# Startup of the hybrid retention/short-conv kernel: modulation vectors, context normalisation, token statistics and load order reworked

A Trainium2 kernel in Tile, reviewed for correctness before it was run.

## The reference

~~~python
import jax, jax.numpy as jnp
from jax import lax
import numpy as np
D_MODEL = 1024
BATCH = 1
SEQ = 1024
DEPTH = 2
GRID_W = 64
CTX_LEN = 256
N_MIXERS = 2
RET_HEADS = 4
RET_QK_DIM = D_MODEL // RET_HEADS
RET_V_DIM = 2 * D_MODEL // RET_HEADS
RET_CHUNK = 128
DECAY_EXP_FWD = 5.0
DECAY_EXP_BWD = 5.5
ROPE_BASE = 10000.0
CONV_WIDTH = 3
FFN_HIDDEN = -(-8 * D_MODEL // (3 * 256)) * 256
N_RET_LAYERS = (DEPTH + N_MIXERS - 1) // N_MIXERS
N_CONV_LAYERS = DEPTH // N_MIXERS
EPS = 1e-6
kernel_name = "hybrid_retention_shortconv_dit"
def rms_norm(x, gain=None):
    xf = x.astype(jnp.float32)
    y = xf * lax.rsqrt(jnp.mean(xf * xf, axis=-1, keepdims=True) + EPS)
    if gain is not None:
        y = y * gain.astype(jnp.float32)
    return y.astype(x.dtype)
def ada_params(cond, w, b):
    return jnp.split(jax.nn.silu(cond) @ w + b, 6, axis=-1)
def modulate(x, shift, scale):
    return x * (1 + scale) + shift
def rope_1d(x, pos):
    n = x.shape[-1] // 2
    freqs = ROPE_BASE ** (-jnp.arange(n, dtype=jnp.float32) / n)
    ang = pos.astype(jnp.float32)[:, None] * freqs[None, :]
    cos, sin = jnp.cos(ang).astype(x.dtype), jnp.sin(ang).astype(x.dtype)
    x1, x2 = x[..., :n], x[..., n:]
    return jnp.concatenate([x1 * cos - x2 * sin, x1 * sin + x2 * cos], axis=-1)
def rope_2d(x, row, col):
    half = x.shape[-1] // 2
    return jnp.concatenate([rope_1d(x[..., :half], row), rope_1d(x[..., half:], col)], axis=-1)
def retention_log_decays():
    h = jnp.arange(RET_HEADS, dtype=jnp.float32)
    lg_f = jnp.log1p(-jnp.exp2(-DECAY_EXP_FWD - h))
    lg_b = jnp.log1p(-jnp.exp2(-DECAY_EXP_BWD - h))
    return lg_f, lg_b
def retention_chunk_scan(q, k, v, log_g, s0):
    bsz, nh, L, _ = q.shape
    dv = v.shape[-1]
    n_chunks = L // RET_CHUNK
    def to_chunks(t):
        return t.reshape(bsz, nh, n_chunks, RET_CHUNK, t.shape[-1]).transpose(2, 0, 1, 3, 4)
    idx = jnp.arange(RET_CHUNK, dtype=jnp.float32)
    diff = idx[:, None] - idx[None, :]
    decay_mat = jnp.where(diff[None] >= 0,
                          jnp.exp(jnp.maximum(diff, 0.0)[None] * log_g[:, None, None]), 0.0)
    q_dec = jnp.exp((idx[None, :] + 1.0) * log_g[:, None])[None, :, :, None]
    k_dec = jnp.exp((RET_CHUNK - 1.0 - idx[None, :]) * log_g[:, None])[None, :, :, None]
    chunk_dec = jnp.exp(RET_CHUNK * log_g)[None, :, None, None]
    def step(s, inp):
        qc, kc, vc = inp
        scores = jnp.einsum('bhid,bhjd->bhij', qc, kc) * decay_mat[None]
        intra = jnp.einsum('bhij,bhje->bhie', scores, vc)
        cross = jnp.einsum('bhid,bhde->bhie', qc * q_dec, s)
        s_new = s * chunk_dec + jnp.einsum('bhjd,bhje->bhde', kc * k_dec, vc)
        return s_new, intra + cross
    _, out = lax.scan(step, s0, (to_chunks(q), to_chunks(k), to_chunks(v)))
    return out.transpose(1, 2, 0, 3, 4).reshape(bsz, nh, L, dv)
def context_state(k, v, log_g, reverse):
    L = k.shape[2]
    j = jnp.arange(L, dtype=jnp.float32)
    dist = j if reverse else (L - 1.0) - j
    w = jnp.exp(dist[None, :] * log_g[:, None])
    return jnp.einsum('bhld,bhle->bhde', k * w[None, :, :, None], v)
def context_parallel(q, k, v, lg_f, lg_b):
    L = q.shape[2]
    idx = jnp.arange(L, dtype=jnp.float32)
    diff = idx[:, None] - idx[None, :]
    d_f = jnp.where(diff[None] >= 0, jnp.exp(jnp.maximum(diff, 0.0)[None] * lg_f[:, None, None]), 0.0)
    d_b = jnp.where(diff[None] <= 0, jnp.exp(jnp.maximum(-diff, 0.0)[None] * lg_b[:, None, None]), 0.0)
    scores = jnp.einsum('bhid,bhjd->bhij', q, k) * (d_f + d_b)[None]
    return jnp.einsum('bhij,bhje->bhie', scores, v)
def retention_output(o, g, w_o):
    bsz, nh, L, dv = o.shape
    o = o * lax.rsqrt(jnp.mean(o * o, axis=-1, keepdims=True) + EPS)
    o = o.transpose(0, 2, 1, 3).reshape(bsz, L, nh * dv).astype(g.dtype)
    return (jax.nn.silu(g) * o) @ w_o
def retention_mixer(ax, ac, w_qkvg, w_o, row, col, with_ctx_out):
    D = D_MODEL
    scale = RET_QK_DIM ** -0.5
    def heads(t, d):
        return t.reshape(t.shape[0], t.shape[1], RET_HEADS, d).transpose(0, 2, 1, 3).astype(jnp.float32)
    qx, kx, vx, gx = jnp.split(ax @ w_qkvg, [D, 2 * D, 4 * D], axis=-1)
    qx = rope_2d(heads(qx, RET_QK_DIM), row, col)
    kx = rope_2d(heads(kx, RET_QK_DIM), row, col) * scale
    vx = heads(vx, RET_V_DIM)
    if with_ctx_out:
        qc, kc, vc, gc = jnp.split(ac @ w_qkvg, [D, 2 * D, 4 * D], axis=-1)
    else:
        kc, vc = jnp.split(ac @ w_qkvg[:, D:4 * D], [D], axis=-1)
    kc = heads(kc, RET_QK_DIM) * scale
    vc = heads(vc, RET_V_DIM)
    lg_f, lg_b = retention_log_decays()
    s_f = context_state(kc, vc, lg_f, reverse=False)
    s_b = context_state(kc, vc, lg_b, reverse=True)
    o_f = retention_chunk_scan(qx, kx, vx, lg_f, s_f)
    o_b = jnp.flip(retention_chunk_scan(jnp.flip(qx, 2), jnp.flip(kx, 2), jnp.flip(vx, 2), lg_b, s_b), 2)
    yx = retention_output(o_f + o_b, gx, w_o)
    yc = None
    if with_ctx_out:
        yc = retention_output(context_parallel(heads(qc, RET_QK_DIM), kc, vc, lg_f, lg_b), gc, w_o)
    return yx, yc
def short_conv(u, w):
    return lax.conv_general_dilated(
        u, w[:, None, :].astype(u.dtype), window_strides=(1,),
        padding=[(CONV_WIDTH // 2, CONV_WIDTH // 2)],
        dimension_numbers=('NWC', 'WIO', 'NWC'), feature_group_count=u.shape[-1])
def conv_mixer(h, w_in, w_conv, w_out):
    b_gate, c_gate, xv = jnp.split(h @ w_in, 3, axis=-1)
    return (b_gate * short_conv(c_gate * xv, w_conv)) @ w_out
def swiglu(h, w1, w3, w2):
    return (jax.nn.silu(h @ w1) * (h @ w3)) @ w2
def setup_inputs(seed: int = 0) -> dict:
    key = jax.random.key(seed)
    ks = jax.random.split(key, 20)
    D, F = D_MODEL, FFN_HIDDEN
    nrm = jax.random.normal
    f32 = jnp.float32
    return {
        "x": nrm(ks[0], (BATCH, SEQ, D), f32),
        "c": nrm(ks[1], (BATCH, D), f32),
        "ctx": nrm(ks[2], (BATCH, CTX_LEN, D), f32),
        "c_ctx": nrm(ks[3], (D,), f32),
        "ada_w": nrm(ks[4], (DEPTH, D, 6 * D), f32) * (0.5 * D ** -0.5),
        "ada_b": nrm(ks[5], (DEPTH, 6 * D), f32) * 0.02,
        "norm_mix": 1.0 + 0.02 * nrm(ks[6], (DEPTH, D), f32),
        "norm_ffn": 1.0 + 0.02 * nrm(ks[7], (DEPTH, D), f32),
        "ret_w_qkvg": nrm(ks[8], (N_RET_LAYERS, D, 6 * D), f32) * D ** -0.5,
        "ret_w_o": nrm(ks[9], (N_RET_LAYERS, 2 * D, D), f32) * (2 * D) ** -0.5,
        "conv_w_in": nrm(ks[10], (N_CONV_LAYERS, D, 3 * D), f32) * D ** -0.5,
        "conv_w": nrm(ks[11], (N_CONV_LAYERS, CONV_WIDTH, D), f32) * CONV_WIDTH ** -0.5,
        "conv_w_out": nrm(ks[12], (N_CONV_LAYERS, D, D), f32) * D ** -0.5,
        "ffn_w1": nrm(ks[13], (DEPTH, D, F), f32) * D ** -0.5,
        "ffn_w3": nrm(ks[14], (DEPTH, D, F), f32) * D ** -0.5,
        "ffn_w2": nrm(ks[15], (DEPTH, F, D), f32) * F ** -0.5,
        "final_norm": 1.0 + 0.02 * nrm(ks[16], (D,), f32),
    }
def reference(x, c, ctx, c_ctx, ada_w, ada_b, norm_mix, norm_ffn, ret_w_qkvg, ret_w_o,
              conv_w_in, conv_w, conv_w_out, ffn_w1, ffn_w3, ffn_w2, final_norm):
    T = x.shape[1]
    rows = T // GRID_W
    row = jnp.repeat(jnp.arange(rows, dtype=jnp.int32), GRID_W)
    col = jnp.tile(jnp.arange(GRID_W, dtype=jnp.int32), rows)
    hx, hc = x, ctx
    for i in range(DEPTH):
        mixer = i % N_MIXERS
        ctx_needed = any(j % N_MIXERS == 0 for j in range(i + 1, DEPTH))
        sh1, sc1, g1, sh2, sc2, g2 = [t[:, None, :] for t in ada_params(c, ada_w[i], ada_b[i])]
        ax = modulate(rms_norm(hx, norm_mix[i]), sh1, sc1)
        if mixer == 0 or ctx_needed:
            csh1, csc1, cg1, csh2, csc2, cg2 = ada_params(c_ctx, ada_w[i], ada_b[i])
            ac = modulate(rms_norm(hc, norm_mix[i]), csh1, csc1)
        if mixer == 0:
            r = i // N_MIXERS
            yx, yc = retention_mixer(ax, ac, ret_w_qkvg[r], ret_w_o[r], row, col, ctx_needed)
        else:
            r = i // N_MIXERS
            yx = conv_mixer(ax, conv_w_in[r], conv_w[r], conv_w_out[r])
            yc = conv_mixer(ac, conv_w_in[r], conv_w[r], conv_w_out[r]) if ctx_needed else None
        hx = hx + g1 * yx
        fx = modulate(rms_norm(hx, norm_ffn[i]), sh2, sc2)
        hx = hx + g2 * swiglu(fx, ffn_w1[i], ffn_w3[i], ffn_w2[i])
        if ctx_needed:
            hc = hc + cg1 * yc
            fc = modulate(rms_norm(hc, norm_ffn[i]), csh2, csc2)
            hc = hc + cg2 * swiglu(fc, ffn_w1[i], ffn_w3[i], ffn_w2[i])
    return rms_norm(hx, final_norm)
_drawn_inputs = setup_inputs
def setup_inputs(seed=0):
    import zlib
    import numpy as np
    out = dict(_drawn_inputs(seed))
    spreads = {}
    factors = {'norm_mix': 3.885, 'norm_ffn': 6.457, 'final_norm': 2.85}
    for name, (base, spread) in spreads.items():
        noise = np.random.default_rng([zlib.crc32(name.encode()), seed]).standard_normal(out[name].shape)
        drawn = base * np.exp(spread * noise) if base else spread * noise
        out[name] = __import__('jax').numpy.asarray(drawn.astype(out[name].dtype))
    for name, factor in factors.items():
        out[name] = (out[name] * factor).astype(out[name].dtype)
    return out
~~~

## The kernel before

This version passed the check below.

Parts that the change does not touch are left out, as marked.

~~~python
from collections import deque
from contextlib import ExitStack
import numpy as np
import concourse.bass as bass
import concourse.tile as tile
from concourse import mybir
from concourse._compat import with_exitstack
from concourse.masks import make_identity
F32 = mybir.dt.float32
F32R = mybir.dt.float32r
I32 = mybir.dt.int32
AF = mybir.ActivationFunctionType
ALU = mybir.AluOpType
P = 128
D = 1024
T = 1024
CTX = 256
TB = 512
NTB = T // TB
KT = D // P
HEADS = 4
DK = 256
DV = 512
NCH = T // P
NCX = CTX // P
FH = 2816
FT = FH // P
EPS = 1e-6
OT = HEADS * DV // P
ADA = ((0, 2), (0, 4), (0, 3), (0, 5), (1, 1), (1, 0), (1, 2), (1, 4), (1, 3), (1, 5))
C_ADAB = 0
C_NMIX = 96
C_NFFN = 112
C_FIN = 128
C_CONV = 136
N_COLS = 160
N_UNITS = 38
N_EXTRA = 6
N_TILES = 12
W_AHEAD = 8
G_AHEAD = 3
ADA_EARLY = 42
ADA_AT = 36
@with_exitstack
def hybrid_kernel(ctx: ExitStack, tc: tile.TileContext, a: dict):
    nc = tc.nc
    const = ctx.enter_context(tc.tile_pool(name="const", bufs=1))
    up = ctx.enter_context(tc.tile_pool(name="up", bufs=N_UNITS))
    tp = ctx.enter_context(tc.tile_pool(name="tp", bufs=N_TILES))
    sm = ctx.enter_context(tc.tile_pool(name="sm", bufs=4))
    dr = ctx.enter_context(tc.tile_pool(name="dr", bufs=1, space=bass.MemoryType.DRAM))
    pp = ctx.enter_context(
        tc.tile_pool(name="pp", bufs=8, space=bass.MemoryType.PSUM, reuse_waits="tile")
    )
    def unit():
        return up.tile([P, 2, 512], F32R, tag="u", name="u")
    def raw():
        return up.tile([P, 1024], F32, tag="u", name="raw")
    def ttile():
        return tp.tile([P, 512], F32, tag="t", name="tt")
    first_phase = ExitStack()
    extra = {"e": first_phase.enter_context(tc.tile_pool(name="ep", bufs=N_EXTRA))}
    def raw2():
        return extra["e"].tile([P, 1024], F32, tag="e", name="raw2")
    def next_phase():
        first_phase.close()
        extra["l"] = ctx.enter_context(tc.tile_pool(name="lp", bufs=2 * N_EXTRA))
    def ttile2():
        return extra["l"].tile([P, 512], F32, tag="l", name="t2")
    def bank():
        return pp.tile([P, 512], F32, tag="p", name="ps")
    cols = const.tile([P, N_COLS], F32, name="cols")
    nc.sync.dma_start(cols, a["cols"])
    cc = const.tile([P, KT, 2], F32, name="cc")
    nc.sync.dma_start(cc, a["cc"])
    sc = const.tile([P, KT, 2], F32, name="sc")
    nc.scalar.activation(sc, cc, AF.Silu)
    ident = const.tile([P, P], F32, name="ident")
    make_identity(nc, ident)
    ones = const.tile([P, P], F32, name="ones")
    nc.vector.memset(ones, 1.0)
    hooks = deque()
    def nothing():
        pass
    def unit_done(n=1):
        for _ in range(n):
            if hooks:
                work = hooks.popleft()
                work()
                if work is nothing:
                    return
    def flush():
        while hooks:
            hooks.popleft()()
    def split(dst_hi, dst_lo, src, negative=False):
        if negative:
            nc.scalar.activation(dst_hi, src, AF.Copy, scale=-1.0)
            nc.vector.scalar_tensor_tensor(
                dst_lo, src, -1.0, dst_hi.bitcast(F32), op0=ALU.mult, op1=ALU.subtract
            )
        else:
            nc.scalar.copy(dst_hi, src)
            nc.vector.tensor_sub(dst_lo, src, dst_hi.bitcast(F32))
    def mm3(ps, w_hi, w_lo, x_hi, x_lo, first, last, group=True):
        kw = {} if group else {"skip_group_check": True}
        nc.tensor.matmul(ps, w_hi, x_lo, start=first, stop=False, **kw)
        nc.tensor.matmul(ps, w_lo, x_hi, start=False, stop=False, **kw)
        nc.tensor.matmul(ps, w_hi, x_hi, start=False, stop=last, **kw)
    def rsqrt(dst, v, n):
        s = sm.tile([P, 8], I32, tag="rs_i", name="rs_i")
        nc.vector.tensor_scalar(
            s[:, :n], v.bitcast(I32), 1, None, op0=ALU.logical_shift_right
        )
        nc.vector.tensor_scalar(
            dst.bitcast(I32), s[:, :n], -1, 1597463007, op0=ALU.mult, op1=ALU.add
        )
        for _ in range(3):
            u = sm.tile([P, 8], F32, tag="rs_u", name="rs_u")
            nc.vector.tensor_tensor(u[:, :n], dst, dst, op=ALU.mult)
            nc.vector.scalar_tensor_tensor(
                u[:, :n], u[:, :n], -0.5, v, op0=ALU.mult, op1=ALU.mult
            )
            nc.vector.scalar_tensor_tensor(
                dst, u[:, :n], 1.5, dst, op0=ALU.add, op1=ALU.mult
            )
    def to_scale(s, gain):
        nc.vector.scalar_tensor_tensor(s, s, 1.0, gain, op0=ALU.add, op1=ALU.mult)
    def ada_raw(b):
        out = []
        for half in range(2):
            r = raw()
            nc.sync.dma_start(r, a["ada_w"][b, :, half * 1024 : (half + 1) * 1024])
            out += [r[:, k * 256 : (k + 1) * 256] for k in range(4)]
        return out
    mods = {k: const.tile([P, KT], F32, name=f"ada_{k[0]}_{k[1]}") for k in ADA}
    gains = {(0, 4): C_NFFN, (1, 1): C_NMIX + 8, (1, 4): C_NFFN + 8}
    c_row = const.tile([P, D], F32, name="c_row")
    ada_w, ada_sums = {}, {}
    def ada_load(t):
        if t < ADA_EARLY:
            r = raw()
            ada_w[t] = [r[:, :512], r[:, 512:]]
            nc.sync.dma_start(r, a["ada_t"][t])
        elif t < len(ADA) * KT:
            ada_w[t] = [ttile2(), ttile2()]
            for e in range(2):
                nc.sync.dma_start(ada_w[t][e], a["ada_t"][t][:, e * 512 : (e + 1) * 512])
    def ada_start():
        nc.sync.dma_start(c_row, a["c_row"].to_broadcast([P, D]))
        nc.scalar.activation(c_row, c_row, AF.Silu)
        ada_load(0)
        ada_load(1)
    def ada_next():
        if not ada_w:
            return
        t = min(ada_w)
        if not ADA_EARLY - 2 <= t < ADA_EARLY:
            ada_load(t + 2)
        w = ada_w.pop(t)
        (i, n), ct = ADA[t // KT], t % KT
        if ct == 0:
            ada_sums[i, n] = sm.tile([P, 2, KT], F32, tag="ada", name="ada")
        sums = ada_sums[i, n]
        for e in range(2):
            k = slice(e * 512, (e + 1) * 512)
            nc.vector.scalar_tensor_tensor(
                w[e], w[e], 1.0, c_row[:, k], op0=ALU.mult, op1=ALU.mult,
                accum_out=sums[:, e, ct : ct + 1],
            )
        if ct == KT - 1:
            out = mods[i, n]
            o = C_ADAB + i * 48 + n * 8
            nc.vector.tensor_add(out, sums[:, 0], sums[:, 1])
            nc.vector.tensor_add(out, out, cols[:, o : o + KT])
            if (i, n) in gains:
                to_scale(out, cols[:, gains[i, n] : gains[i, n] + KT])
    def until(ready):
        while not ready():
            hooks.popleft()()
    def urgent(work):
        hooks.extendleft(reversed(work))
    def ada_both(i, chunk, mid=nothing):
        cps = bank()
        for half in range(2):
            ps = bank()
            for e in range(2):
                r = ada_raw(chunk * 4 + half * 2 + e)
                for kt in range(KT):
                    nc.tensor.matmul(
                        ps[:2, e * 256 : (e + 1) * 256], sc[:, kt], r[kt],
                        start=kt == 0, stop=kt == KT - 1,
                    )
            row = ttile()
            nc.scalar.copy(row[:2], ps[:2])
            if half == 0:
                mid()
            for n in range(4):
                c = half * 4 + n
                nc.tensor.transpose(
                    cps[:, 2 * c : 2 * c + 2], row[:2, n * P : (n + 1) * P], ident[:2, :2]
                )
        out = const.tile([P, KT, 2], F32, name=f"adab_{i}_{chunk}")
        o = C_ADAB + i * 48 + chunk * 8
        nc.vector.tensor_tensor(
            out, cps[:, : 2 * KT].rearrange("p (k v) -> p k v", v=2),
            cols[:, o : o + 8].unsqueeze(2).to_broadcast([P, KT, 2]), op=ALU.add,
        )
        return out
    def sq_add(acc, h, first, n=512, eng=nc.vector):
        if first:
            nc.scalar.activation(acc[:, :n], h, AF.Square)
        else:
            s = ttile()
            nc.scalar.activation(s[:, :n], h, AF.Square)
            eng.tensor_tensor(acc[:, :n], acc[:, :n], s[:, :n], op=ALU.add)
    def rstd(acc, nb, ps):
        for j in range(nb):
            nc.tensor.matmul(
                ps[:, j : j + 1], acc[:, j * P : (j + 1) * P], ones[:, 0:1],
                start=True, stop=True,
            )
        v = sm.tile([P, 8], F32, tag="rs_v", name="rs_v")
        nc.vector.tensor_scalar(
            v[:, :nb], ps[:, :nb], 1.0 / D, EPS, op0=ALU.mult, op1=ALU.add
        )
        y = sm.tile([P, 8], F32, tag="rs_y", name="rs_y")
        rsqrt(y[:, :nb], v[:, :nb], nb)
        return y
    def rstd_diag(acc, n):
        nb = n // P
        y = rstd(acc, nb, bank())
        dg = ttile()
        for j in range(nb):
            nc.vector.tensor_scalar(
                dg[:, j * P : (j + 1) * P], ident, y[:, j : j + 1], None, op0=ALU.mult
            )
        return dg
    def spread(dg, n):
        rb = bank()
        nc.tensor.matmul(rb[:, :n], ones, dg[:, :n], start=True, stop=True)
        return rb
    def grouped(steps, n):
        def run(i):
            for step in steps[i : i + n]:
                step()
        return [lambda i=i: run(i) for i in range(0, len(steps), n)]
    def in_parts(src):
        u = unit()
        split(u[:, 0], u[:, 1], src)
        return u
    S_X = {1: (0, 0), 2: (1, 0), 3: (1, 1)}
    S_ALL = range(1, 8)
    S_AHEAD = 4
# ... lines 254 to 257 left out
    def x_sums(xc, b, kt):
        x11, x12, x21, x22 = (b[kt + 4 * i, j] for i in range(2) for j in range(2))
        def step(n, dst, p, q):
            nc.vector.tensor_sub(dst, p, q)
            x_parts(xc, n, kt, dst)
        def seven():
            nc.vector.tensor_sub(x21, x21, x12)
# ... lines 265 to 271 left out
    S_BATCH = (1, 2, 5, 6, 7, 3, 4)
    def winograd(xc, blocks, alloc=raw, order=(0, 1), also=nothing, batch=0):
        seq = [(p, n) for n in S_BATCH for p in range(batch)]
        steady = len(seq)
        seq += [(batch, 2), (batch, 1)]
        for p in range(batch, len(blocks)):
            seq += [(p, 5), (p, 6), (p + 1, 2), (p, 7), (p + 1, 1), (p, 4), (p, 3)]
        seq = [(p, n) for p, n in seq if p < len(blocks)]
        raws, ws = {}, {}
        def load(p, j):
            if p < len(blocks):
                r = alloc()
                src = blocks[p][0]
                nc.sync.dma_start(r, src[:, j * 1024 : (j + 1) * 1024])
                if p < batch and j:
                    nc.gpsimd.dma_start(r[:, :512], src[:, 1536:], accum_op=ALU.add)
                raws[p] = [*raws.get(p, ()), r[:, :512], r[:, 512:]]
# ... lines 289 to 330 left out
    def winograd_products(xc, blocks, tail, seq, ws, weight, order, also, steady):
        banks, m = {}, {}
        for i, (p, n) in enumerate(seq):
            consume = blocks[p][1]
            if i == len(seq) - tail[0]:
                tail[1]()
            until(lambda: i in ws and len(xc[n]) == 4)
            weight(i + S_AHEAD)
            first = n in (1, 2, 5)
            where = p, {2: "b", 5: "c", 3: "c"}.get(n, "a")
            if first:
                banks[where] = bank()
            ps, w = banks[where], ws.pop(i)
            for kt in range(4):
                c = slice(kt * P, (kt + 1) * P)
                x = xc[n][kt]
                mm3(
                    ps, w[:, 0, c], w[:, 1, c], x[:, 0], x[:, 1],
                    first and kt == 0, kt == 3, False,
                )
            two, one = (2, 1) if i >= steady else (1, 2)
            if n in (two, 6, 7):
                m[p, n] = ttile()
                nc.scalar.copy(m[p, n], ps)
            if n == one:
                t = m.pop((p, two))
                nc.vector.tensor_add(t, t, ps)
                consume(0, order[0], t, True)
            if n == 7:
                t = m.pop((p, 7))
                nc.vector.tensor_add(t, t, banks[p, "c"])
                consume(1, order[1], t, True)
            if n == 4:
                consume(1, order[0], ps, False)
            if n == 3:
                t = m.pop((p, 6))
                nc.vector.tensor_add(t, t, ps)
                consume(0, order[1], t, True)
            also()
            unit_done(2 if i < steady and n in (1, 2) else 1)
    def spilled(name, *counts, shape=(P, 512)):
        if not counts:
            return dr.tile(list(shape), F32, name=name)
        return [spilled(f"{name}_{i}", *counts[1:], shape=shape) for i in range(counts[0])]
    q_d = spilled("q_d", HEADS, 2, NTB)
    k_d = spilled("k_d", HEADS, (NCH + NCX) // 2)
    v_d = spilled("v_d", HEADS, NCH + NCX)
    g_d = spilled("g_d", HEADS, NCH)
    s_d = spilled("s_d", HEADS, NTB)
    og_d = spilled("og_d", HEADS, NTB, shape=(P, 4, 512))
    os_d = spilled("os_d", 4, HEADS // 2, shape=(P, 4, 512))
    x_d = spilled("x_d", 7, FT // 2)
    h_d = spilled("h_d", KT, NTB)
    def piece(src):
        out = []
        for e in range(2):
            r = raw2()
            nc.sync.dma_start(r, src[:, e * 1024 : (e + 1) * 1024])
            out += [r[:, :512], r[:, 512:]]
        return out
    ct = [ttile() for _ in range(KT // 2)]
    for t, src in zip(ct, a["cxT"]):
        nc.scalar.dma_start(t, src)
    ch = [ct[kt // 2][:, (kt % 2) * CTX : (kt % 2 + 1) * CTX] for kt in range(KT)]
    acc = ttile()
    for kt, h in enumerate(ch):
        sq_add(acc, h, kt == 0, CTX)
    box = {}
    s1 = ada_both(0, 1, lambda: box.update(dg=rstd_diag(acc, CTX)))
    to_scale(s1, cols[:, C_NMIX : C_NMIX + 8].unsqueeze(2).to_broadcast([P, KT, 2]))
    ctx_blocks = [a["w_kc"][0, j] for j in range(2)]
    ctx_blocks += [a["w_v"][h // 2, h % 2] for h in range(HEADS)]
    c_raws, c_ws = {}, {}
    def ctx_load(n):
        if n < 2 * len(ctx_blocks):
            c_raws[n] = piece(ctx_blocks[n // 2][n % 2])
    def ctx_weight(b, kt):
        if b < len(ctx_blocks):
            c_ws[b, kt] = in_parts(c_raws[2 * b + kt // 4][kt % 4])
    def middle():
        rb = spread(box["dg"], CTX)
        for kt, h in enumerate(ch):
            nc.vector.scalar_tensor_tensor(
                h, h, s1[:, kt, 1:2], rb[:, :CTX], op0=ALU.mult, op1=ALU.mult
            )
        ctx_load(0)
        ctx_load(1)
        for kt in range(4):
            ctx_weight(0, kt)
    sh1 = ada_both(0, 0, middle)
    ac = {}
    for kt, h in enumerate(ch):
        if kt % 2 == 0:
            x = unit()
        ac[kt] = x[:, :, (kt % 2) * CTX : (kt % 2 + 1) * CTX]
        sh = sh1[:, kt, 1:2]
        nc.scalar.activation(ac[kt][:, 0], h, AF.Identity, bias=sh)
        nc.vector.scalar_tensor_tensor(
            ac[kt][:, 1], h, sh, ac[kt][:, 0].bitcast(F32), op0=ALU.add, op1=ALU.subtract
        )
    xr = [raw() for _ in range(KT)]
    xt = {(kt, tb): xr[kt][:, tb * TB : (tb + 1) * TB] for kt in range(KT) for tb in range(NTB)}
    xc = {n: {} for n in S_ALL}
    def load_x(tb):
        for kt in range(KT):
            nc.sync.dma_start(xt[kt, tb], a["xT"][kt, tb])
    def x_hooks(tb):
        box = {}
        def sq(k2):
            if k2 == 0:
                box["acc"] = ttile()
            for kt in (2 * k2, 2 * k2 + 1):
                sq_add(box["acc"], xt[kt, tb], kt == 0, TB, nc.gpsimd)
        def diag():
            box["dg"] = rstd_diag(box["acc"], TB)
        def mod(k2):
            if k2 == 0:
                box["rb"] = spread(box["dg"], TB)
            for kt in (2 * k2, 2 * k2 + 1):
                h = xt[kt, tb]
                nc.vector.scalar_tensor_tensor(
                    h, h, s1[:, kt, 0:1], box["rb"], op0=ALU.mult, op1=ALU.mult
                )
                nc.scalar.activation(h, h, AF.Identity, bias=sh1[:, kt, 0:1])
        return (
            [lambda k2=k2: sq(k2) for k2 in range(4)],
            [nothing, diag, nothing, nothing] + [lambda k2=k2: mod(k2) for k2 in range(4)],
        )
    x_made = {}
    def x_operand(n, kt):
        if n in S_X:
            i, j = S_X[n]
            x_parts(xc, n, kt, xt[kt + 4 * i, j])
            return
        if kt not in x_made:
            x_made[kt] = x_sums(xc, xt, kt)
        x_made[kt][n]()
    def operand_hooks(n):
        return [lambda kt=kt: x_operand(n, kt) for kt in range(4)]
    kdec = const.tile([P, HEADS, NCH + NCX, 2], F32, name="kdec")
    nc.scalar.dma_start(kdec, a["kdec"])
    odec = const.tile([P, HEADS, 2], F32, name="odec")
# ... lines 473 to 476 left out
    ]
    steps = NCX + NCH
    vs, qh, kh, sh, st, s_hl, part, loaded, gates = {}, {}, {}, {}, {}, {}, {}, {}, {}
    ss = [sm.tile([P, NCH], F32, name=f"ss{h}", bufs=1) for h in range(HEADS)]
    ys = [sm.tile([P, NCH], F32, name=f"ys{h}", bufs=1) for h in range(HEADS)]
    def chunk(n, d):
        return NCH + n if n < NCX else (n - NCX if d == 0 else NCH + NCX - 1 - n)
    def get(key, src):
        if key not in loaded:
            t = ttile2() if key[0] in roomy else ttile()
            nc.sync.dma_start(t, src)
            loaded[key] = t
    def load_update(h, n, d):
        c = chunk(n, d)
        get(("k", h, c // 2, d), k_d[h][c // 2])
        get(("v", h, c), v_d[h][c])
# ... lines 493 to 506 left out
    def prepare_update(h, n, d):
# ... lines 508 to 511 left out
        t = pool.tile([P, 2, DK], F32R, tag=tag, name="kh")
# ... lines 513 to 521 left out
    def prepare_queries(h, n, d):
# ... lines 523 to 529 left out
        if d == 0 and (h, c // 4) not in sh:
            t = unit()
            split(t[:, 0], t[:, 1], loaded["s", h, c // 4])
            sh[h, c // 4] = t
    def update(h, n, d):
        c = chunk(n, d)
        if n == 0:
# ... lines 537 to 577 left out
    def rms(h):
        vv = sm.tile([P, 8], F32, tag="rs_v", name="rs_v")
# ... lines 580 to 603 left out
    def o_place(h, c):
# ... lines 605 to 612 left out
        def part(*k):
            return o_parts[p, *k, c4 // 2]
        def store(dst, src):
            if c4 % 2:
                nc.gpsimd.dma_start(dst[:, c4 - 1 : c4 + 1].rearrange("p c x -> p (c x)"), src)
        def late():
# ... lines 619 to 624 left out
            else:
                nc.gpsimd.dma_start(og_d[h][1][:, c4], og)
                t1, x12, x21 = part(0, 0), part(0, 1), part(1, 0)
                nc.vector.tensor_sub(t1[:, e], og, t1[:, e])
# ... lines 629 to 633 left out
        return og, late
    seq = [(None, [(0, n) for n in range(NCX)])]
    for h in range(HEADS):
        for n in range(NCX, steps):
            if n < steps - 1:
                nxt = [(h, n)]
            else:
                nxt = [(h + 1, m) for m in range(NCX)] if h + 1 < HEADS else []
            seq.append(((h, n), nxt))
    def ahead(i, on_read, on_update, d):
        if i < len(seq):
            if seq[i][0] is not None:
                on_read(*seq[i][0], d)
            for u in seq[i][1]:
# ... lines 648 to 658 left out
    def ctx_out(b, t, ps):
        out = ttile()
        nc.scalar.copy(out, ps)
        if b >= 2:
            nc.scalar.dma_start(v_d[b - 2][NCH + t], out)
            return
        for e in range(2):
            nc.scalar.dma_start(
                k_d[2 * b + e][NCH // 2][:, t * DK : (t + 1) * DK], out[:, e * DK : (e + 1) * DK]
            )
    def ctx_layer(tail):
        load_x(0)
        ctx_load(2)
        load_x(1)
        for kt in range(4, KT):
            ctx_weight(0, kt)
        for b in range(len(ctx_blocks)):
            ps = [bank() for _ in range(NCX)]
            if b == len(ctx_blocks) - 1:
                urgent(tail)
            for kt in range(KT):
                if kt % 4 == 0:
                    ctx_load(2 * b + 3 + kt // 4)
                ctx_weight(b + 1, kt)
                w = c_ws.pop((b, kt))
                for t in range(NCX):
                    x = ac[kt][:, :, t * P : (t + 1) * P]
                    mm3(ps[t], x[:, 0], x[:, 1], w[:, 0], w[:, 1], kt == 0, kt == KT - 1)
                if kt % 2 == 1:
                    unit_done(2 if b > 1 and kt % 4 == 1 else 1)
            for t in range(NCX):
                ctx_out(b, t, ps[t])
    T_ORDER = (2, 1, 5, 6, 7, 4, 3)
    T_PIECE = {2: ("12",), 1: ("11",), 5: ("21", "22")}
    def by_tokens(blocks):
        seq = [(p, n) for p in range(len(blocks)) for n in T_ORDER]
        raws, ws = {}, {}
        def load_piece(p, name):
            raws[p, name] = piece(blocks[p][0][int(name[0]) - 1, int(name[1]) - 1])
        def load(i):
            if i < len(seq):
                p, n = seq[i]
                for name in T_PIECE.get(n, ()):
                    load_piece(p, name)
            if 2 <= i < len(seq) + 2 and seq[i - 2][1] == 6:
                load_piece(seq[i - 2][0], "12")
        def weight(i, kt):
            if i < len(seq):
                p, n = seq[i]
                wa, wb, wc, wd = (
                    raws[p, k][kt] if (p, k) in raws else None for k in ("11", "12", "21", "22")
                )
                src = {1: wa, 2: wb, 3: wb, 4: wd, 5: wc, 6: wc}.get(n)
                if n == 5:
                    nc.vector.tensor_add(wc, wc, wd)
                elif n == 6:
                    nc.vector.tensor_sub(wc, wc, wa)
                elif n == 7:
                    src = ttile()
                    nc.vector.tensor_sub(src, wd, wc)
                elif n == 3:
                    nc.vector.tensor_sub(wb, wb, wc)
                ws[i, kt] = in_parts(src)
        def loads():
            load(0)
            load(1)
        ahead = [loads] + [lambda kt=kt: weight(0, kt) for kt in range(4)]
        return ahead, lambda at={}: by_tokens_products(blocks, seq, ws, load, weight, at)
    def by_tokens_products(blocks, seq, ws, load, weight, at):
        banks, m = {}, {}
        for i, (p, n) in enumerate(seq):
            if i in at:
                at[i]()
            load(i + 2)
            until(lambda: len(xc[n]) == 4 and len(ws) >= 4)
            consume = blocks[p][1]
            w = [ws.pop((i, kt)) for kt in range(4)]
            for t in range(4):
# ... lines 737 to 762 left out
                if t % 2:
                    blocks[p][2]()
    def turned(h, c0, k2):
        ps = bank()
        for e in range(2):
# ... lines 768 to 796 left out
    def rotary(alloc, done):
        early = {}
        def consume(j, tb, ps, own):
# ... lines 800 to 802 left out
            cos, sin = (r[:, tb * TB : (tb + 1) * TB] for r in rope["t"])
            x = early.pop(tb)
            first, other = (sin, cos) if j == 0 else (cos, sin)
            r, c = alloc(), ttile()
            out = [r[:, :TB], r[:, TB:]]
            nc.gpsimd.tensor_tensor(out[0], x, first, op=ALU.mult)
            nc.gpsimd.tensor_tensor(x, x, other, op=ALU.mult)
            nc.vector.tensor_tensor(c, ps, sin if j else cos, op=ALU.mult)
            nc.vector.tensor_tensor(out[1], ps, cos if j else sin, op=ALU.mult)
            def sums():
                if j:
                    nc.vector.tensor_sub(out[0], out[0], c)
# ... lines 815 to 817 left out
                done(tb, out)
            urgent([nothing, sums])
        return consume
    def head_blocks(h):
# ... lines 822 to 826 left out
        def keys(tb, ks):
            def both():
                for e in range(2):
                    turned(h, tb * 4 + e * 2, [k[:, e * 2 * P : (e + 1) * 2 * P] for k in ks])
            hooks.extend([lambda: scores(h, tb, qs[tb], ks), both])
        return [
            (a["w_q"][h], rotary(raw2, queries)),
            (a["w_k"][h], rotary(raw, keys)),
        ]
    def valued(p):
        def consume(j, c, ps, own):
            t = ps
            if not own:
                t = ttile()
                nc.scalar.copy(t, ps)
            nc.scalar.dma_start(v_d[2 * p + j][c], t)
        return consume
    def gated(p):
        def consume(j, c, ps, own):
            t = ps if own else ttile()
            nc.scalar.activation(t, ps, AF.Silu)
            nc.scalar.dma_start(g_d[2 * p + j][c], t)
        return consume
    (sq0, mod0), (sq1, mod1) = x_hooks(0), x_hooks(1)
    hooks.extend(sq0 + mod0)
    for f, g in zip(sq1, operand_hooks(2)):
        hooks.extend([f, g])
    hooks.extend(operand_hooks(1) + mod1)
    for n in T_ORDER[2:]:
        hooks.extend(operand_hooks(n))
    v_ahead, v_products = by_tokens(
        [(a["w_v"][p], valued(p), ada_next if p else nothing) for p in range(2)]
    )
    qk_ahead, qk_products = winograd(
        xc, [x for h in range(HEADS) for x in head_blocks(h)], raw2
    )
    g_ahead, g_products = by_tokens([(a["w_g"][p], gated(p), ada_next) for p in range(2)])
    last = 2 * len(T_ORDER) - 1
    def close():
        next_phase()
        start()
    ctx_layer(v_ahead)
    hooks.append(ada_start)
    v_products({last - 1: load_rope, last: lambda: urgent(qk_ahead)})
    mask = rope["mask"]
# ... lines 872 to 874 left out
    H = {}
    D_OUT = {1: (0, 0), 5: (1, 1), 6: (0, 1), 3: (0, 1), 7: (1, 1), 2: (0, 0), 4: (1, 0)}
    D_AHEAD = 3
    TOKENS = slice(0, TB)
    LATER = slice(0, TB // 2), slice(TB // 2, TB)
    D_LOADS = 3
    D_FIRST = (1, 5, 6)
    def down(src, nh, w, gate, residual, order, consume, then=(), last=False):
        seq = [(n, i) for n in (1, 5, 6, 3, 7, 4, 2) for i in range(nh)]
        wr, ws, xl, xs, accs = {}, {}, {}, {}, {}
        def w_load(k, half):
            if k not in wr:
                wr[k] = raw()
            c = slice(half * 512, (half + 1) * 512)
            nc.sync.dma_start(wr[k][:, c], w[k][:, c])
        def w_add(i):
            nc.gpsimd.dma_start(wr[i][:, 512:], w[nh + i][:, 512:], accum_op=ALU.add)
        loaded = [0]
        def x_loads(end, must=False):
            while loaded[0] < min(end, len(seq)):
                m = loaded[0]
                if src(*seq[m]) is None:
                    if not must:
                        return
# ... lines 899 to 923 left out
        def load_h():
            for kt in range(4, KT):
                H[kt, order[0]] = ttile2()
                nc.sync.dma_start(H[kt, order[0]], residual(kt, order[0]))
        def update(n, kt, tb, ps, t):
            g = gate[:, kt : kt + 1]
            if n in D_FIRST:
# ... lines 931 to 1059 left out
    def modulator(up, s, sh):
        xc, _, _, order = up
        box = {}
        def one(kt, tb, rb):
            i, j = kt // 4, order.index(tb)
            h, k = H[kt, tb], slice(kt, kt + 1)
# ... lines 1066 to 1072 left out
        def steps(tb):
            if not box:
                box["sh"] = sm.tile([P, KT], F32, tag="nsh", name="nsh", bufs=2)
                nc.vector.tensor_scalar(box["sh"], sh, -1.0, None, op0=ALU.mult)
            return [lambda rb, kt=kt: one(kt, tb, rb) for kt in range(KT)]
        return steps
    def up_layer(blocks, batch, order, also=nothing):
        xc = {n: {} for n in S_ALL}
        ahead, products = winograd(xc, blocks, raw, order, also, batch)
        def run(tail):
            x11, x12, x21, x22 = (
                [H[kt + 4 * i, order[j]] for kt in range(4)] for i in range(2) for j in range(2)
            )
            def add(dst, src):
                for d, t in zip(dst, src):
                    nc.gpsimd.dma_start(d, t, accum_op=ALU.add)
# ... lines 1089 to 1131 left out
    def result(tb):
        def one(kt, rb):
            t = ttile()
            nc.vector.scalar_tensor_tensor(
# ... lines 1136 to 1151 left out
    def result_tile(kt, t):
        h = H[kt, 1][:, t]
        nc.scalar.activation(h, h, AF.Copy, scale=cols[:, C_FIN + kt : C_FIN + kt + 1])
    def result_norm(acc, t):
        return rstd(acc[:, t], (t.stop - t.start) // P, bank())
    def result_end(y, t):
# ... lines 1158 to 1249 left out
def _constants():
# ... lines 1251 to 1253 left out
    ang = np.concatenate(
        [pos.astype(np.float32)[None] * freqs[:, None] for pos in (tok // 64, tok % 64)]
    ).astype(np.float64)
    rope = np.stack([np.cos(ang), np.sin(ang)], axis=1)
# ... lines 1258 to 1261 left out
    p = np.arange(P)
    kdec = np.zeros((P, HEADS, NCH + NCX, 2), np.float64)
    for c in range(NCH):
        i = (c * P + p)[:, None]
        kdec[:, :, c, 0] = np.exp(-(i + 1) * lf) * scale
        kdec[:, :, c, 1] = np.exp((i - T) * lb) * scale
    for c in range(NCX):
        i = (c * P + p)[:, None]
        kdec[:, :, NCH + c, 0] = np.exp((CTX - 1 - i) * lf) * scale
        kdec[:, :, NCH + c, 1] = np.exp(i * lb) * scale
    odec = np.stack([np.exp((p[:, None] + 1) * lf), np.exp((P - p[:, None]) * lb)], axis=2)
    j, i = p[:, None, None], p[None, None, :]
    both = np.where(j < i, 1.0, np.where(j == i, 2.0, np.exp((j - i) * (lf + lb)[None, :, None])))
    mask = both * np.exp(-(j + 1) * lf[None, :, None]) * scale
    return {
        "rope": rope.astype(np.float32),
        "kdec": kdec.astype(np.float32),
        "odec": odec.astype(np.float32),
        "mask": mask.astype(np.float32).reshape(P, -1),
    }
def _blocks(w, nk):
    return w.reshape(nk, P, -1, 2, P).transpose(2, 1, 3, 0, 4).reshape(-1, P, nk * 256)
def _col(v):
    return v.reshape(-1, KT, P).transpose(2, 0, 1).reshape(P, -1)
def _layout(i):
    w = i["ret_w_qkvg"][0]
    perm = np.arange(DK).reshape(2, 2, DK // 4).transpose(1, 0, 2).reshape(-1)
    wq = [w[:, h * DK : (h + 1) * DK][:, perm] for h in range(HEADS)]
    wk = [w[:, D + h * DK : D + (h + 1) * DK][:, perm] for h in range(HEADS)]
    def pieces(x):
        x = x.reshape(2, 4, P, -1, 2, 512).transpose(3, 4, 0, 2, 1, 5)
        return x.reshape(-1, 2, 2, P, 2048)
    def rows(w):
        return w.reshape(-1, P, w.shape[-1])
    def paired(w):
        x = w.reshape(D, 2, -1, P).transpose(0, 2, 1, 3).reshape(D, -1)
        return _blocks(x, KT)
    heads = i["ret_w_o"][0].reshape(HEADS, DV, D)
    arrays = {
        "xT": i["x"][0].reshape(NTB, TB, KT, P).transpose(2, 0, 3, 1),
        "cxT": i["ctx"][0].reshape(CTX, KT // 2, 2, P).transpose(1, 3, 2, 0)
        .reshape(KT // 2, P, 2 * CTX),
        "cc": np.stack([_col(i["c"][0]), _col(i["c_ctx"])], axis=2),
        "cols": np.concatenate(
            [_col(i["ada_b"]), _col(i["norm_mix"]), _col(i["norm_ffn"]), _col(i["final_norm"]),
             _col(i["conv_w"][0])], axis=1,
        ),
        "c_row": i["c"],
        "ada_w": i["ada_w"][0, :, : 2 * D].reshape(KT, P, -1, 256).transpose(2, 1, 0, 3)
        .reshape(-1, P, KT * 256),
        "ada_t": np.concatenate([i["ada_w"][l, :, n * D : (n + 1) * D].T for l, n in ADA])
        .reshape(-1, P, D),
        "w_q": np.concatenate([_blocks(x, KT) for x in wq]),
        "w_k": np.concatenate([_blocks(x, KT) for x in wk]),
        "w_kc": pieces(np.concatenate(wk, axis=1)),
        "w_v": pieces(w[:, 2 * D : 4 * D]),
        "w_g": pieces(w[:, 4 * D :]),
        "w_o": rows(heads[[0, 2, 1, 3]]),
        "w1": np.stack([paired(x) for x in i["ffn_w1"]]),
        "w3": np.stack([paired(x) for x in i["ffn_w3"]]),
        "w2": np.stack([rows(x) for x in i["ffn_w2"]]),
        "w_ci": np.stack([paired(x) for x in np.split(i["conv_w_in"][0], 3, axis=1)]),
        "w_co": rows(i["conv_w_out"][0]),
    }
    arrays.update(_constants())
    return {k: np.ascontiguousarray(v) for k, v in arrays.items()}
def kernel(**inputs):
# ... lines 1329 to 1333 left out
    for name, v in given.items():
        arrays[f"in_{name}"] = v
        aps[name] = nc.dram_tensor(
            f"in_{name}", v.shape, mybir.dt.from_np(v.dtype), kind="ExternalInput"
        ).ap()
    aps["outT"] = nc.dram_tensor("out_T", (D, TB), F32, kind="ExternalOutput").ap()
    aps["out"] = nc.dram_tensor("out", (T - TB, D), F32, kind="ExternalOutput").ap()
# ... lines 1341 to 1343 left out
    out = r.results[0]
    return np.concatenate([out["out_T"].T, out["out"]])[None]
~~~

## The change

The change shortens the kernel's opening phase. The first loads are pinned in program order on the sync queue. Half of the layer-0 shift vector moves from TensorE to VectorE dot products against silu(c) and silu(c_ctx) rows, and the transposes of each half are deferred so that TensorE does not wait on them. The sums of squares of x now come from token-major rows through ScalarE's accumulator output instead of squares, adds and a ones matmul. The load order and the hook schedule of the context layer are adjusted to match.

~~~diff
--- before.py
+++ after.py
@@ -68,12 +68,16 @@
     def ttile2():
         return extra["l"].tile([P, 512], F32, tag="l", name="t2")
     def bank():
         return pp.tile([P, 512], F32, tag="p", name="ps")
+    def in_order(dst, src):
+        tc.keep_in_program_order(nc.sync.dma_start(dst, src))
+    cc = const.tile([P, KT, 2], F32, name="cc")
+    in_order(cc, a["cc"])
+    cx_row = raw()
+    nc.scalar.dma_start(cx_row[:1], a["cx_row"])
     cols = const.tile([P, N_COLS], F32, name="cols")
-    nc.sync.dma_start(cols, a["cols"])
-    cc = const.tile([P, KT, 2], F32, name="cc")
-    nc.sync.dma_start(cc, a["cc"])
+    nc.scalar.dma_start(cols, a["cols"])
     sc = const.tile([P, KT, 2], F32, name="sc")
     nc.scalar.activation(sc, cc, AF.Silu)
     ident = const.tile([P, P], F32, name="ident")
     make_identity(nc, ident)
@@ -128,9 +132,9 @@
     def ada_raw(b):
         out = []
         for half in range(2):
             r = raw()
-            nc.sync.dma_start(r, a["ada_w"][b, :, half * 1024 : (half + 1) * 1024])
+            in_order(r, a["ada_w"][b, :, half * 1024 : (half + 1) * 1024])
             out += [r[:, k * 256 : (k + 1) * 256] for k in range(4)]
         return out
     mods = {k: const.tile([P, KT], F32, name=f"ada_{k[0]}_{k[1]}") for k in ADA}
     gains = {(0, 4): C_NFFN, (1, 1): C_NMIX + 8, (1, 4): C_NFFN + 8}
@@ -145,10 +149,8 @@
             ada_w[t] = [ttile2(), ttile2()]
             for e in range(2):
                 nc.sync.dma_start(ada_w[t][e], a["ada_t"][t][:, e * 512 : (e + 1) * 512])
     def ada_start():
-        nc.sync.dma_start(c_row, a["c_row"].to_broadcast([P, D]))
-        nc.scalar.activation(c_row, c_row, AF.Silu)
         ada_load(0)
         ada_load(1)
     def ada_next():
         if not ada_w:
@@ -178,64 +180,77 @@
         while not ready():
             hooks.popleft()()
     def urgent(work):
         hooks.extendleft(reversed(work))
-    def ada_both(i, chunk, mid=nothing):
-        cps = bank()
-        for half in range(2):
-            ps = bank()
-            for e in range(2):
-                r = ada_raw(chunk * 4 + half * 2 + e)
-                for kt in range(KT):
-                    nc.tensor.matmul(
-                        ps[:2, e * 256 : (e + 1) * 256], sc[:, kt], r[kt],
-                        start=kt == 0, stop=kt == KT - 1,
-                    )
-            row = ttile()
-            nc.scalar.copy(row[:2], ps[:2])
-            if half == 0:
-                mid()
+    def ada_half(cps, chunk, half, between=nothing):
+        ps = bank()
+        raws = []
+        for e in range(2):
+            raws.append(ada_raw(chunk * 4 + half * 2 + e))
+            between()
+        for e, r in enumerate(raws):
+            for kt in range(KT):
+                nc.tensor.matmul(
+                    ps[:2, e * 256 : (e + 1) * 256], sc[:, kt], r[kt],
+                    start=kt == 0, stop=kt == KT - 1,
+                )
+        row = ttile()
+        nc.scalar.copy(row[:2], ps[:2])
+        def turn():
             for n in range(4):
                 c = half * 4 + n
                 nc.tensor.transpose(
                     cps[:, 2 * c : 2 * c + 2], row[:2, n * P : (n + 1) * P], ident[:2, :2]
                 )
-        out = const.tile([P, KT, 2], F32, name=f"adab_{i}_{chunk}")
-        o = C_ADAB + i * 48 + chunk * 8
+        return turn
+    def ada_bias(out, src, chunk, c):
+        o = C_ADAB + chunk * 8
+        bias = cols[:, o + c.start : o + c.stop].unsqueeze(2)
         nc.vector.tensor_tensor(
-            out, cps[:, : 2 * KT].rearrange("p (k v) -> p k v", v=2),
-            cols[:, o : o + 8].unsqueeze(2).to_broadcast([P, KT, 2]), op=ALU.add,
+            out[:, c], src, bias.to_broadcast([P, c.stop - c.start, 2]), op=ALU.add
         )
-        return out
+    early_w = []
+    def early_load():
+        early_w.append(raw())
+        in_order(early_w[-1], a["ada_e"][len(early_w) - 1])
+    def early_sums(n, sums, v, out):
+        for e in range(2):
+            k = slice(e * 512, (e + 1) * 512)
+            nc.vector.scalar_tensor_tensor(
+                out, early_w[n][:, k], 1.0, (c_row, cx_row)[v][:, k], op0=ALU.mult, op1=ALU.mult,
+                accum_out=sums[:, e, n, v : v + 1],
+            )
     def sq_add(acc, h, first, n=512, eng=nc.vector):
         if first:
             nc.scalar.activation(acc[:, :n], h, AF.Square)
         else:
             s = ttile()
             nc.scalar.activation(s[:, :n], h, AF.Square)
             eng.tensor_tensor(acc[:, :n], acc[:, :n], s[:, :n], op=ALU.add)
+    def root(sums, nb):
+        v = sm.tile([P, 8], F32, tag="rs_v", name="rs_v")
+        nc.vector.tensor_scalar(
+            v[:, :nb], sums, 1.0 / D, EPS, op0=ALU.mult, op1=ALU.add
+        )
+        y = sm.tile([P, 8], F32, tag="rs_y", name="rs_y")
+        rsqrt(y[:, :nb], v[:, :nb], nb)
+        return y
     def rstd(acc, nb, ps):
         for j in range(nb):
             nc.tensor.matmul(
                 ps[:, j : j + 1], acc[:, j * P : (j + 1) * P], ones[:, 0:1],
                 start=True, stop=True,
             )
-        v = sm.tile([P, 8], F32, tag="rs_v", name="rs_v")
-        nc.vector.tensor_scalar(
-            v[:, :nb], ps[:, :nb], 1.0 / D, EPS, op0=ALU.mult, op1=ALU.add
-        )
-        y = sm.tile([P, 8], F32, tag="rs_y", name="rs_y")
-        rsqrt(y[:, :nb], v[:, :nb], nb)
-        return y
-    def rstd_diag(acc, n):
-        nb = n // P
-        y = rstd(acc, nb, bank())
+        return root(ps[:, :nb], nb)
+    def diagonals(y, n):
         dg = ttile()
-        for j in range(nb):
+        for j in range(n // P):
             nc.vector.tensor_scalar(
                 dg[:, j * P : (j + 1) * P], ident, y[:, j : j + 1], None, op0=ALU.mult
             )
         return dg
+    def rstd_diag(acc, n):
+        return diagonals(rstd(acc, n // P, bank()), n)
     def spread(dg, n):
         rb = bank()
         nc.tensor.matmul(rb[:, :n], ones, dg[:, :n], start=True, stop=True)
         return rb
@@ -380,45 +395,71 @@
     og_d = spilled("og_d", HEADS, NTB, shape=(P, 4, 512))
     os_d = spilled("os_d", 4, HEADS // 2, shape=(P, 4, 512))
     x_d = spilled("x_d", 7, FT // 2)
     h_d = spilled("h_d", KT, NTB)
-    def piece(src):
+    def piece(src, load=nc.sync.dma_start):
         out = []
         for e in range(2):
             r = raw2()
-            nc.sync.dma_start(r, src[:, e * 1024 : (e + 1) * 1024])
+            load(r, src[:, e * 1024 : (e + 1) * 1024])
             out += [r[:, :512], r[:, 512:]]
         return out
+    for e in range(2):
+        k, ps = slice(e * 512, (e + 1) * 512), bank()
+        nc.tensor.matmul(ps, ones[:1], cx_row[:1, k], start=True, stop=True)
+        nc.scalar.activation(cx_row[:, k], ps, AF.Silu)
+    s1 = const.tile([P, KT, 2], F32, name="adab_0_1")
+    sh1 = const.tile([P, KT, 2], F32, name="adab_0_0")
+    early = sm.tile([P, 2, KT // 2, 2], F32, name="early", bufs=1)
+    junk = ttile()
+    cps = bank()
+    turn = ada_half(cps, 1, 0)
     ct = [ttile() for _ in range(KT // 2)]
     for t, src in zip(ct, a["cxT"]):
-        nc.scalar.dma_start(t, src)
+        in_order(t, src)
+    early_load()
     ch = [ct[kt // 2][:, (kt % 2) * CTX : (kt % 2 + 1) * CTX] for kt in range(KT)]
     acc = ttile()
     for kt, h in enumerate(ch):
         sq_add(acc, h, kt == 0, CTX)
-    box = {}
-    s1 = ada_both(0, 1, lambda: box.update(dg=rstd_diag(acc, CTX)))
+    early_sums(0, early, 1, junk)
+    dg = rstd_diag(acc, CTX)
+    turn()
+    turn = ada_half(cps, 1, 1)
+    in_order(c_row, a["c_row"].to_broadcast([P, D]))
+    nc.scalar.activation(c_row, c_row, AF.Silu)
+    for n in range(1, KT // 2):
+        early_load()
+        early_sums(n, early, 1, junk)
+    turn()
+    ada_bias(s1, cps[:, : 2 * KT].rearrange("p (k v) -> p k v", v=2), 1, slice(0, KT))
     to_scale(s1, cols[:, C_NMIX : C_NMIX + 8].unsqueeze(2).to_broadcast([P, KT, 2]))
     ctx_blocks = [a["w_kc"][0, j] for j in range(2)]
     ctx_blocks += [a["w_v"][h // 2, h % 2] for h in range(HEADS)]
     c_raws, c_ws = {}, {}
     def ctx_load(n):
         if n < 2 * len(ctx_blocks):
-            c_raws[n] = piece(ctx_blocks[n // 2][n % 2])
+            c_raws[n] = piece(ctx_blocks[n // 2][n % 2], in_order)
     def ctx_weight(b, kt):
         if b < len(ctx_blocks):
             c_ws[b, kt] = in_parts(c_raws[2 * b + kt // 4][kt % 4])
-    def middle():
-        rb = spread(box["dg"], CTX)
-        for kt, h in enumerate(ch):
-            nc.vector.scalar_tensor_tensor(
-                h, h, s1[:, kt, 1:2], rb[:, :CTX], op0=ALU.mult, op1=ALU.mult
-            )
-        ctx_load(0)
-        ctx_load(1)
-        for kt in range(4):
-            ctx_weight(0, kt)
-    sh1 = ada_both(0, 0, middle)
+    cps = bank()
+    turn = ada_half(cps, 0, 0)
+    rb = spread(dg, CTX)
+    for kt, h in enumerate(ch):
+        nc.vector.scalar_tensor_tensor(
+            h, h, s1[:, kt, 1:2], rb[:, :CTX], op0=ALU.mult, op1=ALU.mult
+        )
+    for n in range(KT // 2):
+        early_sums(n, early, 0, junk)
+    nc.vector.tensor_add(early[:, 0], early[:, 0], early[:, 1])
+    ada_bias(sh1, early[:, 0], 0, slice(KT // 2, KT))
+    ctx_load(0)
+    ctx_load(1)
+    turn()
+    ada_bias(sh1, cps[:, :KT].rearrange("p (k v) -> p k v", v=2), 0, slice(0, KT // 2))
+    for kt in range(4):
+        ctx_weight(0, kt)
     ac = {}
     for kt, h in enumerate(ch):
         if kt % 2 == 0:
             x = unit()
@@ -430,20 +471,25 @@
         )
     xr = [raw() for _ in range(KT)]
     xt = {(kt, tb): xr[kt][:, tb * TB : (tb + 1) * TB] for kt in range(KT) for tb in range(NTB)}
     xc = {n: {} for n in S_ALL}
+    xrows, x_ss = {}, const.tile([P, NCH], F32, name="x_ss")
     def load_x(tb):
         for kt in range(KT):
-            nc.sync.dma_start(xt[kt, tb], a["xT"][kt, tb])
+            in_order(xt[kt, tb], a["xT"][kt, tb])
+    def load_rows(tb):
+        for c in range(tb * 4, tb * 4 + 4):
+            xrows[c] = raw()
+            in_order(xrows[c], a["xr"][c])
     def x_hooks(tb):
         box = {}
         def sq(k2):
-            if k2 == 0:
-                box["acc"] = ttile()
-            for kt in (2 * k2, 2 * k2 + 1):
-                sq_add(box["acc"], xt[kt, tb], kt == 0, TB, nc.gpsimd)
+            c = tb * 4 + k2
+            nc.scalar.activation(
+                xrows[c], xrows[c], AF.Square, accum_out=x_ss[:, c : c + 1]
+            )
         def diag():
-            box["dg"] = rstd_diag(box["acc"], TB)
+            box["dg"] = diagonals(root(x_ss[:, tb * 4 : tb * 4 + 4], 4), TB)
         def mod(k2):
             if k2 == 0:
                 box["rb"] = spread(box["dg"], TB)
             for kt in (2 * k2, 2 * k2 + 1):
@@ -668,9 +714,8 @@
             )
     def ctx_layer(tail):
         load_x(0)
         ctx_load(2)
-        load_x(1)
         for kt in range(4, KT):
             ctx_weight(0, kt)
         for b in range(len(ctx_blocks)):
             ps = [bank() for _ in range(NCX)]
@@ -678,15 +723,19 @@
                 urgent(tail)
             for kt in range(KT):
                 if kt % 4 == 0:
                     ctx_load(2 * b + 3 + kt // 4)
+                    if b == 0:
+                        load_rows(kt // 4)
+                    elif (b, kt) == (1, 0):
+                        load_x(1)
                 ctx_weight(b + 1, kt)
                 w = c_ws.pop((b, kt))
                 for t in range(NCX):
                     x = ac[kt][:, :, t * P : (t + 1) * P]
                     mm3(ps[t], x[:, 0], x[:, 1], w[:, 0], w[:, 1], kt == 0, kt == KT - 1)
                 if kt % 2 == 1:
-                    unit_done(2 if b > 1 and kt % 4 == 1 else 1)
+                    unit_done(2 if b else 1)
             for t in range(NCX):
                 ctx_out(b, t, ps[t])
     T_ORDER = (2, 1, 5, 6, 7, 4, 3)
     T_PIECE = {2: ("12",), 1: ("11",), 5: ("21", "22")}
@@ -847,9 +896,9 @@
             nc.scalar.activation(t, ps, AF.Silu)
             nc.scalar.dma_start(g_d[2 * p + j][c], t)
         return consume
     (sq0, mod0), (sq1, mod1) = x_hooks(0), x_hooks(1)
-    hooks.extend(sq0 + mod0)
+    hooks.extend([nothing] * 6 + sq0 + mod0)
     for f, g in zip(sq1, operand_hooks(2)):
         hooks.extend([f, g])
     hooks.extend(operand_hooks(1) + mod1)
     for n in T_ORDER[2:]:
@@ -1298,18 +1347,21 @@
         return _blocks(x, KT)
     heads = i["ret_w_o"][0].reshape(HEADS, DV, D)
     arrays = {
         "xT": i["x"][0].reshape(NTB, TB, KT, P).transpose(2, 0, 3, 1),
+        "xr": i["x"][0].reshape(NCH, P, D),
         "cxT": i["ctx"][0].reshape(CTX, KT // 2, 2, P).transpose(1, 3, 2, 0)
         .reshape(KT // 2, P, 2 * CTX),
         "cc": np.stack([_col(i["c"][0]), _col(i["c_ctx"])], axis=2),
         "cols": np.concatenate(
             [_col(i["ada_b"]), _col(i["norm_mix"]), _col(i["norm_ffn"]), _col(i["final_norm"]),
              _col(i["conv_w"][0])], axis=1,
         ),
         "c_row": i["c"],
+        "cx_row": i["c_ctx"][None],
         "ada_w": i["ada_w"][0, :, : 2 * D].reshape(KT, P, -1, 256).transpose(2, 1, 0, 3)
         .reshape(-1, P, KT * 256),
+        "ada_e": i["ada_w"][0, :, D // 2 : D].T.reshape(-1, P, D),
         "ada_t": np.concatenate([i["ada_w"][l, :, n * D : (n + 1) * D].T for l, n in ADA])
         .reshape(-1, P, D),
         "w_q": np.concatenate([_blocks(x, KT) for x in wq]),
         "w_k": np.concatenate([_blocks(x, KT) for x in wk]),
~~~

## The check

The check is the build for the chip, then a run in the instruction-level simulator with its race detector on. The run must end, and the outputs must be finite and agree with the reference within bounds. The ways it can end:

A. it passes
B. a data race: two accesses to the same memory (SBUF, PSUM or DRAM) that nothing orders, a PSUM bank conflict among them
C. a semaphore race: a wait that different increments can meet, or an increment or clear that is not ordered with a wait and can change what the wait sees
D. deadlock or hang: instructions wait on each other for ever, whether the build finds the cycle, the simulator stops, or the run times out
E. NaN or inf turns up in an output or on the way
F. wrong values: finite, but they differ from the reference by more than the check allows
G. a read of memory that was never written or still holds another tile's data, or an access out of bounds
H. the build refuses the kernel: no space, an operand or instruction that the hardware rules do not allow, or a check of the builder such as low-precision accumulation
I. the chip stops the program with an error

## The review, before the run

**cx_row.** One row arrives by `nc.scalar.dma_start(cx_row[:1], ...)`. For each half, `ones[:1]` times `cx_row[:1, k]` spreads it to 128 partitions in PSUM, and Silu writes `cx_row[:, k]`. The first Silu touches columns 0–511 and the second matmul reads 512–1023. Nothing reads partitions 1–127 before ScalarE fills them. Safe.

**Split of the shift vector.** `ada_e` is columns 512–1023 transposed, so block n holds output kt = 4+n. `sums[:, e, n, v]` receives two half dot products, and `early[:, 0] + early[:, 1]` completes them. `ada_bias(..., slice(KT // 2, KT))` covers kt 4–7. `ada_half(cps, 0, 0)` uses blocks 0 and 1, fills `cps[:, :8]`, and serves kt 0–3. v=0 picks c and v=1 picks c_ctx, matching `cc`. All sixteen entries of `early` are written before the add. `c_row` gets Silu before its first v=0 use and is no longer transformed in `ada_start`, so Silu is not applied twice.

**Deferred transposes.** Each `turn` closes over its own `row`, `half` and `cps`. The two accumulation groups in `ps` run one after the other, and the transposes accumulate nothing. The bias read follows the last `turn()`.

**Token sums.** `xr[c]` has partition = token and free = D, so `x_ss[:, c]` is the sum for token c*128+p. `diagonals` then uses the same layout as the old ones matmul. `root` reads only four written columns.

**Hook timing.** Block 0 pops four `nothing`. Block 1 pops the other two, then sq0 in pairs. Both `load_rows` calls were made in block 0, so `xrows[c]` exists. Block 2 runs diag and the first two mods. Blocks 3–4 finish mod0, sq1 and operands 2 and 1. Block 5 runs the five tail hooks and diag1. The queue left for `v_products` begins with one `nothing` and the modulation steps of mod1, the same as before the change. `load_x(1)` at (1, 0) precedes mod1.

**Slots, in program order.**
- "u" (38): during startup, cx_row, four early tiles and four ada halves at most. In the context layer, 4 for ac, 8 for xr, 8 for xrows and 9 weights give 29. The rows are dead once xc[2] is complete, and xc[1] brings it to 29 again.
- "t" (12): row, four ct, acc, a scratch square, junk and dg stay at about eight.
- "e" (6): at most three pieces of two.
- "p" (8): cps, ps, rb and the rstd bank fit. In the context layer there are two ps plus one rb.

Every slot wait points to accessors earlier in the code. Program order is therefore a valid schedule, and pinning sync DMAs in that order cannot close a cycle.

**Races.** Tile generates the waits, and no hand semaphore appears. The added DMAs read only input tensors. The in-place Square on `xrows[c]` is elementwise and its output is never reused.

**Numerics.** The new sums are fp32 over 512 or 1024 terms, no worse than the old route.

**Least trusted place.** SBUF space. The large pools take 38*4 + 12*2 + 6*4 = 200 KiB of the roughly 208 KiB that the Trainium skill's SBUF page gives as usable. The visible const and sm tiles take about 7.8 KB of the 8 KiB left. The change adds only `x_ss` (32 B) and `early` (64 B), because the two adab tiles existed before. The visible total still fits, though left-out tiles could use some of the room left. The second doubt is `tc.keep_in_program_order`, which is not used elsewhere in the visible code. ScalarE's accumulator output must also overwrite rather than add to the unwritten `x_ss`.

Chances: A 83%, B 2%, C 1%, D 4%, E 1%, F 2%, G 1%, H 6%, I 0%.

Forecast: A

## The result

The version passed the check. It also gave the right result on a Trainium2 chip.

## Why

The pass is explained by five places. No run with a part left out is shown, so the slips below are not run.

**Two groups in one PSUM bank.** `ada_half` loads both raws first, then runs `for e, r in enumerate(raws):` outside `for kt in range(KT):`. The e=0 group finishes its eight matmuls before `start=kt == 0` of e=1 clears the bank's written-bits. The Trainium skill's PSUM page says such a clear leaves data alone but makes an open group's next matmul overwrite. Swapping the two loops would therefore have lost part of the e=0 sum, unless the group check (which `skip_group_check` turns off elsewhere) refused it first.

**Deferred transposes.** `turn` keeps its own `row`, `half` and `cps`, and the eight transposes of chunk 1 only overwrite, so nothing accumulates across them. For chunk 0 only half 0 exists, and the code reads `cps[:, :KT]`, which is exactly the eight columns written (2c and 2c+1 for c = 0 to 3). Keeping the old `cps[:, : 2 * KT]` would have taken in eight columns that this bank tile never wrote.

**The split shift vector.** `ada_e` holds columns 512 to 1023 as four blocks of 128, so block n is kt = 4+n. The biases go to `slice(KT // 2, KT)` and `slice(0, KT // 2)`, which together fill `sh1`. `(c_row, cx_row)[v]` follows the order of `cc`: c first, c_ctx second. Swapping that pair would have made `early_sums(0, early, 1, junk)` read `c_row` ahead of its load in the code. `c_row` is loaded and passed through Silu before the v=0 sums, and both lines are gone from `ada_start`. Removing only the load there would have applied Silu twice.

**Token sums.** `accum_out=x_ss[:, c : c + 1]` writes a tile that the visible code never clears. The simulator fills unwritten memory with NaN, and the outputs were finite, so the accumulator output replaces the old contents. `xr[c]` has tokens on partitions, so the values that `root` makes of columns `tb * 4` to `tb * 4 + 3` are what `diagonals` multiplies into `ident`.

**Slots and pinned loads.** Among the visible "u" tiles, startup takes 1 for `cx_row`, 12 for three `ada_half` calls and 4 for `early_load`. Then come 4 weights, 4 for `ac`, 8 for `xr` and 4 more weights, 37 in all. `load_rows(0)` in block 0 takes the 38th for c=0, so its c=1 tile is the first that needs a released slot.

The startup tiles have all had their last read by then. The matmuls on the ada raws and the `early_sums` calls stand earlier in the code than that load, so the waiter comes after the holders. Code order is a valid schedule, and pinning the sync loads to it adds no cycle. If the last `early_sums` pass had been moved behind the context layer, its tiles could not have served as free slots.

The hook order holds too. Both `load_rows` calls fall in block 0, while the four squares of `sq0` run at the last two hook calls of block 1. `load_x(1)` stands at block 1, before any hook of `mod1`. This order of load and reader does not rest on the six `nothing` entries: without them, the first square would still follow `load_rows(0)`. They place the squares later in the code.

What is not settled: the full effect of `keep_in_program_order`, the exact SBUF margin, and the tiles in left-out lines. The build accepted all three.

## On a chip

A simulator pass leaves open whether ScalarE's table-based Silu stays within bounds on silicon, and whether the ordering that the race detector accepted, PSUM banks included, holds at real timing. Here the version also gave the right result on a Trainium2 chip, which answers the first for that run and shows no sign of a fault in the second; this rests on that result, not on a study of timings.

## The review in hindsight

The forecast was right. The deciding step was "Every slot wait points to accessors earlier in the code. Program order is therefore a valid schedule", together with the hook count that places `load_rows` and `load_x(1)` before their readers. Recounting the hooks gives the same order, including the one `nothing` left ahead of the modulation steps of `mod1`.

One part is thinner than it looks. The "u" pool was counted by live tiles, 29 at the peak, and no point was named where a tile first needs a released slot. Counting its tiles in order of first write puts that point at the second row tile of `load_rows(0)`, which is the first case in the "u" pool that the deadlock argument has to cover. The conclusion stands.

The doubt about ScalarE's accumulator output was left open before the run. The finite outputs close it. Whether SBUF has room was also left open, and the build closed it.

## What to carry to other kernels

When loads are pinned to code order, count tiles of a tag in order of first write and find the first one that needs a released slot; for it and each later one, check that all accesses to the tile to be released stand earlier in the code. When work queued as hooks is moved, replay the pops call by call and check that each load precedes its reader. When half of a result moves to another engine, check that every reader's slice covers exactly what is still written there.
